# A change to a kernel

A Trainium2 kernel in Tile for eight cores. Each change is traced through the code before it is run; then its result is given, and at the end why.

## The inputs

From the reference program:

~~~python
D_MODEL = 1024
BATCH = 1
SEQ = 1024
DEPTH = 1
CHUNK = 64
MIX_WIDTH = D_MODEL
ATTN_WIDTH = MIX_WIDTH // 2
N_HEADS = 8
HEAD_DIM = ATTN_WIDTH // N_HEADS
POOL_WIDTH = MIX_WIDTH - ATTN_WIDTH
POOL_WINDOWS = (2, 4, 8, 16)
N_POOL_GROUPS = len(POOL_WINDOWS)
POOL_GROUP = POOL_WIDTH // N_POOL_GROUPS
IN_WIDTH = 3 * ATTN_WIDTH + N_HEADS + POOL_WIDTH
D_FF = -(-(8 * D_MODEL) // (3 * 256)) * 256
Q_BLOCK = 128
EPS = 1e-6
kernel_name = "fox_pool_hybrid_block"
_drawn_inputs = setup_float32
def setup_float32(seed: int = 0) -> dict:
    key = jax.random.key(0)
    ks = jax.random.split(key, 13)
    f32 = jnp.float32
    nrm = lambda k, shape, scale: jax.random.normal(k, shape, f32) * scale
    return {
        "x": jax.random.normal(ks[0], (BATCH, SEQ, D_MODEL), f32),
        "norm1_g": 1.0 + nrm(ks[1], (DEPTH, D_MODEL), 0.05),
        "w_in": nrm(ks[2], (DEPTH, D_MODEL, IN_WIDTH), D_MODEL ** -0.5),
        "b_forget": 2.0 + nrm(ks[3], (DEPTH, N_HEADS), 0.5),
        "w_pool": nrm(ks[4], (DEPTH, N_POOL_GROUPS, POOL_GROUP, POOL_GROUP), POOL_GROUP ** -0.5),
        "pool_scale": 1.0 + nrm(ks[5], (DEPTH, POOL_WIDTH), 0.1),
        "w_out": nrm(ks[6], (DEPTH, MIX_WIDTH, D_MODEL), MIX_WIDTH ** -0.5),
        "norm2_g": 1.0 + nrm(ks[7], (DEPTH, D_MODEL), 0.05),
        "w_gate": nrm(ks[8], (DEPTH, D_MODEL, D_FF), D_MODEL ** -0.5),
        "w_up": nrm(ks[9], (DEPTH, D_MODEL, D_FF), D_MODEL ** -0.5),
        "w_down": nrm(ks[10], (DEPTH, D_FF, D_MODEL), D_FF ** -0.5),
        "final_g": 1.0 + nrm(ks[11], (D_MODEL,), 0.05),
    }
def setup_float32(seed=0):
    import zlib
    import numpy as np
    out = dict(_drawn_inputs(seed))
    spreads = {}
    factors = {}
    for name, (base, spread) in spreads.items():
        noise = np.random.default_rng([zlib.crc32(name.encode()), seed]).standard_normal(out[name].shape)
        drawn = base * np.exp(spread * noise) if base else spread * noise
        out[name] = __import__('jax').numpy.asarray(drawn.astype(out[name].dtype))
    for name, factor in factors.items():
        out[name] = (out[name] * factor).astype(out[name].dtype)
    return out
def setup_inputs():
    return {k: jnp.asarray(v).astype(jnp.bfloat16) for k, v in setup_float32(0).items()}
~~~

## The kernel

This version passes the check below.

~~~python
import random
import numpy as np
import ml_dtypes
import concourse.bass as bass
from concourse import mybir
from concourse.libnrt import PhysicalAddress, get_dma_mask_from_physical, logical_to_physical_core_id
from concourse.kernels.custom_comms.mesh import tile_mesh_alltoall_device
BF = mybir.dt.bfloat16
F32 = mybir.dt.float32
ALU = mybir.AluOpType
ACT = mybir.ActivationFunctionType
AX = mybir.AxisListType
ET = mybir.EngineType
G8 = [list(range(8))]
EPS = 1e-6
NEG = -1e30
HF = 1408
NF = 11
FG = [(0, 2), (2, 2), (4, 2), (6, 2), (8, 2), (10, 1)]
def input_shard_spec():
    return {}
def _consts():
    p = np.arange(128)
    ident = np.eye(128, dtype=np.float32)
    bands = np.zeros((4, 128, 272), np.float32)
    for g, w in enumerate((2, 4, 8, 16)):
        t, s = p[:, None], p[None, :]
        inside = (t <= s) & (t >= s - w + 1)
        bands[g, :, 0:128] = inside / w - ident
        bands[g, :, 128:256] = inside / np.minimum(s + 1, w) - ident
        s16 = np.arange(16)[None, :]
        bands[g, :, 256:272] = (t - 128 >= s16 - w + 1) / w
    return bands.astype(ml_dtypes.bfloat16)
class Plan:
    LAT = {"T": 0.2, "V": 0.13, "S": 0.16, "P": 0.2, "D": 0.0}
    def __init__(self, banks, alloc, filler):
        self.ops, self.banks, self.alloc, self.filler, self.tiles = [], banks, alloc, filler, {}
        self.rank = 0
    def add(self, eng, dur, fn, r=(), w=(), ps=(), t0=0.0, lat=0.0):
        self.ops.append((eng, dur, fn, tuple(r), tuple(w), tuple(ps), t0, self.rank, lat))
    def graph(self):
        ops, n = self.ops, len(self.ops)
        deps = [set() for _ in range(n)]
        last_w, readers, self.users = {}, {}, {}
        for i, (eng, dur, fn, r, w, ps, t0, rank, lat) in enumerate(ops):
            for k in ps:
                self.users.setdefault(k, []).append(i)
            for k in r:
                if k in last_w:
                    deps[i].add(last_w[k])
                readers.setdefault(k, []).append(i)
            for k in w:
                if k in last_w:
                    deps[i].add(last_w[k])
                deps[i].update(readers.get(k, ()))
                last_w[k] = i
                readers[k] = []
            deps[i].discard(i)
        self.succ = [[] for _ in range(n)]
        for i in range(n):
            for d in deps[i]:
                self.succ[d].append(i)
        self.deps = deps
        self.tail = [0.0] * n
        for i in reversed(range(n)):
            self.tail[i] = ops[i][1] + ops[i][8] + max([self.tail[j] + self.LAT[ops[i][0]] for j in self.succ[i]], default=0.0)
    def simulate(self, prio, bucket, pe_free):
        ops, n = self.ops, len(self.ops)
        end, free = [None] * n, {"T": pe_free}
        missing = [len(d) for d in self.deps]
        ready = {i: ops[i][6] for i in range(n) if not missing[i]}
        uses_left = {k: len(u) for k, u in self.users.items()}
        uses_end = dict.fromkeys(self.users, 0.0)
        bank_of, bank_tile, order = {}, [None] * self.banks, []
        while ready:
            best = None
            for i, t in ready.items():
                eng, ps = ops[i][0], ops[i][5]
                t = max(t, free.get(eng, 0.0))
                bank = None
                if ps and ps[0] not in bank_of:
                    for b, k in enumerate(bank_tile):
                        tb = 0.0 if k is None else (None if uses_left[k] else uses_end[k] + 0.2)
                        if tb is not None and (bank is None or tb < bank[0]):
                            bank = (tb, b)
                    if bank is None:
                        continue
                    t = max(t, bank[0])
                cand = (int(t / bucket), prio[i], i, t, bank)
                if best is None or cand < best:
                    best = cand
            if best is None:
                return None
            _, _, i, t, bank = best
            eng, dur, ps = ops[i][0], ops[i][1], ops[i][5]
            if bank is not None:
                bank_of[ps[0]] = bank[1]
                bank_tile[bank[1]] = ps[0]
            order.append((i, t))
            del ready[i]
            free[eng] = end[i] = t + dur
            for k in ps:
                uses_left[k] -= 1
                uses_end[k] = max(uses_end[k], end[i])
            for j in self.succ[i]:
                missing[j] -= 1
                if not missing[j]:
                    ready[j] = max([ops[j][6]] + [end[d] + ops[d][8] + (0.06 if ops[d][0] == ops[j][0] else self.LAT[ops[d][0]]) for d in self.deps[j]])
        return max(end), order, bank_of
    def emit(self, pe_free=0.0, tries=300):
        self.graph()
        n, rng, best = len(self.ops), random.Random(7), None
        for step in range(tries):
            a, b, noise = rng.choice((0.0, 0.5, 1.0, 2.0, 4.0)), rng.choice((0.1, 0.25, 0.5)), (rng.choice((0.3, 1.0, 3.0)) if step > 15 else 0.0)
            prio = [a * 4.0 * self.ops[i][7] - self.tail[i] + noise * rng.random() for i in range(n)]
            got = self.simulate(prio, b, pe_free)
            if got is not None and (best is None or got[0] < best[0]):
                best = got
        _, order, bank_of = best
        print("PLANBEST", best[0])
        pe = pe_free
        for i, t in order:
            eng, dur, fn, r, w, ps, t0, rank, lat = self.ops[i]
            for k in ps:
                if k not in self.tiles:
                    self.tiles[k] = self.alloc(k, bank_of[k])
            if eng == "T":
                self.filler(t - pe)
                pe = t + dur
            fn()
        return best[0]
def on_chip(arm):
    rank = arm.logical % 8
    phys = [logical_to_physical_core_id(arm.logical - rank + r, arm.node_id_4, trn_type="TRN2") for r in range(8)]
    return rank, phys
def send_to_root(tc, dst, src, more):
    with tc.collective(replica_groups=G8, shared_outs=[dst], sems=2 + more) as cc:
        passed = cc.remote_sem_update_broadcast(cc.sems[2]).ins if more else None
        for arm in tc.SwitchCoreId([ET.Pool], n=256):
            rank, phys = on_chip(arm)
            masks = [get_dma_mask_from_physical(p, phys[0]) for p in phys]
            pa = PhysicalAddress.from_phys(phys[0])
            cc.remote_dma(dst[:, rank, :], src, remote_sem=cc.sems[rank // 4], pid=pa.pnc, routing_id=pa.rid, dma_engine_mask=masks[rank])
            if rank == 0:
                for h in range(2):
                    cc.wait_inc(cc.sems[h], sum(bin(m).count("1") for m in masks[4 * h:4 * h + 4]), acquire=[dst[:, 4 * h:4 * h + 4, :]])
        if more:
            cc.wait_inc(cc.sems[2], passed.remote_sem_inc(), acquire=[dst])
def send_to_partner(tc, dst, src):
    with tc.collective(replica_groups=G8, shared_outs=[dst], sems=2) as cc:
        passed = cc.remote_sem_update_broadcast(cc.sems[1]).ins
        for arm in tc.SwitchCoreId([ET.Pool], n=256):
            rank, phys = on_chip(arm)
            mask = get_dma_mask_from_physical(phys[rank], phys[rank ^ 1])
            pa = PhysicalAddress.from_phys(phys[rank ^ 1])
            cc.remote_dma(dst, src, remote_sem=cc.sems[0], pid=pa.pnc, routing_id=pa.rid, dma_engine_mask=mask)
            cc.wait_inc(cc.sems[0], bin(mask).count("1"), acquire=[dst])
        cc.wait_inc(cc.sems[1], passed.remote_sem_inc(), acquire=[dst])
def kernel(tc, ins, outs):
    nc = tc.nc
    bands_d = nc.inline_tensor(_consts(), name="cst_bands")
    pid = nc.sync.partition_id()
    x, w_in, w_out = ins["x"], ins["w_in"], ins["w_out"]
    V, S, T, P = nc.vector, nc.scalar, nc.tensor, nc.gpsimd
    with (
        tc.sbuf_pool(name="sb", bufs=1) as sb,
        tc.sbuf_pool(name="wk", bufs=2) as wk,
        tc.manual_schedule(engines={ET.SP, ET.PE, ET.Activation, ET.DVE}),
        tc.psum_pool(name="one", bufs=1) as pso,
        tc.psum_pool(name="fill", bufs=1) as psf,
        nc.allow_non_contiguous_dma(reason="column slices of the weights"),
    ):
        tile = lambda name, shape, dt: sb.tile(shape, dt, name=name)
        cb = tile("cb", [128, 384], BF)
        cf = tile("cf", [128, 256], F32)
        band = tile("band", [128, 272], BF)
        vt = tile("vt", [8, 128], BF)
        bfor = tile("bfor", [128, 1], BF)
        psc = tile("psc", [128, 1], BF)
        fing = tile("fing", [128, 1024], BF)
        g2b = tile("g2b", [128, 1024], BF)
        xown = tile("xown", [128, 1024], BF)
        xres = [tile(f"xres{h}", [128, 1024], BF) for h in range(2)]
        wuv = tile("wuv", [128, 8, 193], BF)
        wqk = tile("wqk", [128, 8, 128], BF)
        wpl = tile("wpl", [128, 64], BF)
        wo = [tile(f"wo{c}", [128, 8, 512], BF) for c in range(2)]
        wgu = [tile(f"wgu{i}", [128, 2, 8, n * 128], BF) for i, (_, n) in enumerate(FG)]
        wd = [tile(f"wd{c}", [128, NF, 512], BF) for c in range(2)]
        ident, m_qk, m_kq = cb[:, 0:128], cb[:, 128:256], cb[:, 256:384]
        D = nc.sync.dma_start
        wi = w_in[0].rearrange("(k p) c -> p k c", p=128)
        D(out=xown[:], in_=x[0, bass.ds(pid * 128, 128), :])
        D(out=vt[:], in_=ins["norm1_g"].rearrange("o (k p) -> (o k) p", p=128))
        D(out=wuv[:, :, 128:192], in_=wi[:, :, bass.ds(pid * 64 + 1024, 64)])
        D(out=wuv[:, :, 0:128], in_=wi[:, :, bass.ds((pid // 2) * 128 + 1544, 128)])
        D(out=wuv[:, :, 192:193], in_=wi[:, :, bass.ds(pid + 1536, 1)])
        D(out=wqk[:, :, 0:64], in_=wi[:, :, bass.ds(pid * 64, 64)])
        D(out=wqk[:, :, 64:128], in_=wi[:, :, bass.ds(pid * 64 + 512, 64)])
        D(out=bfor[:], in_=ins["b_forget"][0:1, bass.ds(pid, 1)].to_broadcast([128, 1]))
        S.preload_act_table_set("natural_log_exp_and_others")
        zz = tile("zz", [128, 512], BF)
        g1c = tile("g1c", [128, 8], F32)
        zero4 = tile("zero4", [128, 4], F32)
        epsc = tile("epsc", [128, 1], F32)
        qm = tile("qm", [67, 1024], BF)
        km = tile("km", [67, 1024], BF)
        hl = tile("hl", [128, 8, 3], BF)
        uv = tile("uv", [128, 8, 193], BF)
        bfor32 = tile("bfor32", [128, 1], F32)
        psc32 = tile("psc32", [128, 1], F32)
        hT = sb.tile([128, 2, 8, 4, 128], BF, name="hT", tag="hT")
        hsrc = tile("hsrc", [128, 2, 4, 128], BF)
        xs = tile("xs", [128, 1024], BF)
        zf, lf, cum, cneg, negp, negq, az, ee, ll = [tile(n, [128, 8], F32) for n in "zf lf cum cneg negp negq az ee ll".split()]
        negm = tile("negm", [128, 8], BF)
        pt = tile("pt", [128, 8, 1024], BF)
        at = tile("at", [128, 8, 64], BF)
        pooled = tile("pooled", [128, 1024], BF)
        ms = [tile(f"ms{h}", [128, 4, 2, 128], BF) for h in range(2)]
        mr = [tile(f"mr{h}", [128, 8, 128], BF) for h in range(2)]
        st = tile("st", [128, 16], F32)
        y = [tile(f"y{h}", [128, 1024], F32) for h in range(2)]
        yg = [tile(f"yg{h}", [128, 1024], F32) for h in range(2)]
        yb = [tile(f"yb{h}", [128, 1024], BF) for h in range(2)]
        h2T = [tile(f"h2T{h}", [128, 8, 128], BF) for h in range(2)]
        aT = [tile(f"aT{h}", [128, NF, 128], BF) for h in range(2)]
        pb = [tile(f"pb{h}", [128, 1024], BF) for h in range(2)]
        rb = [tile(f"rb{h}", [128, 1024], BF) for h in range(2)]
        ob = [tile(f"ob{h}", [128, 1024], BF) for h in range(2)]
        og = []
        V.memset(zz[:], 0.0)
        V.memset(cb[:, 0:128], 1.0)
        V.memset(cb[:, 128:384], 0.0)
        V.memset(cf[:, 0:128], 1.0)
        V.memset(cf[:, 128:256], -1.0)
        P.memset(epsc[:], EPS)
        sel = lambda t, op, fill, sign: P.affine_select(out=t, in_=t, pattern=[[-sign, 128]], compare_op=op, fill=fill, base=0, channel_multiplier=sign)
        sel(cb[:, 0:128], ALU.is_equal, 0.0, 1)
        sel(cb[:, 128:256], ALU.is_ge, NEG, 1)
        sel(cb[:, 256:384], ALU.is_ge, NEG, -1)
        sel(cf[:, 0:128], ALU.is_gt, 0.0, 1)
        P.memset(uv[:, :, 192:193], 1.0)
        P.memset(hl[:, :, 0:1], 1.0)
        P.memset(zero4[:], 0.0)
        V.memset(qm[64:67, :], 1.0)
        V.memset(qm[64:65, :], 0.0)
        fill = psf.tile([128, 512], F32, name="fill")
        def fill_pe(n):
            for _ in range(n):
                T.matmul(fill[:], zz[:, 0:128], zz[:], start=True, stop=True)
        fill_pe(9)
        pl = Plan(7, lambda k, b: pso.tile([128, 512], F32, name=k, tag=f"bank{b}"), lambda gap: fill_pe(int(max(0.0, gap) * 0.6 / 0.3)))
        tl = pl.tiles
        def rsqrt(out, tmp, in_):
            S.activation(tmp, in_, ACT.Ln, bias=epsc[:in_.shape[0]])
            S.activation(out, tmp, ACT.Exp, scale=-0.5)
        def square_sum(dst, src):
            junk = sb.tile([128, 1024], BF, name="junk", tag="junk")
            S.activation(junk[:src.shape[0], :src.shape[1]], src, ACT.Square, scale=1.0 / 32.0, accum_out=dst)
        def norm_rows():
            square_sum(st[:, 0:1], xown[:])
            rsqrt(st[:, 1:2], st[:, 2:3], st[:, 0:1])
            V.tensor_scalar(xs[:], xown[:], st[:, 1:2], None, ALU.mult)
            t = pso.tile([128, 512], F32, name="tp", tag="bank0")[:].bitcast(BF)
            for k in range(8):
                T.transpose(t[:, k * 128:(k + 1) * 128], xs[:, k * 128:(k + 1) * 128], ident)
            t3 = t.rearrange("p (h k s) -> p h k s", h=2, k=4)
            V.tensor_copy(hsrc[:, 0], t3[:, 0])
            S.copy(hsrc[:, 1], t3[:, 1])
            with tc.collective(replica_groups=G8, shared_outs=[hT[:]], sems=2) as cc:
                for h in range(2):
                    cc.remote_dma_broadcast_einops(hT[:, h].rearrange("p r k s -> p r (k s)"), hsrc[:, h].rearrange("p k s -> p (k s)"), remote_sem=cc.sems[h], repeat="R p f -> S p R f")
                for h in range(2):
                    cc.wait_inc(cc.sems[h], 16, acquire=[hT[:, h]])
        def gains(name, w, dur, arrive, on_pool):
            for k in range(8):
                e, E = ("P", P) if k in on_pool else ("V", V)
                pl.add(e, dur * (4 if e == "P" else 1), (lambda k, E: lambda: E.tensor_scalar(w[:, k, :], w[:, k, :], g1c[:, k:k + 1], None, ALU.mult))(k, E), r=["g1"], w=[f"{name}{k}"], t0=arrive)
        def proj_uvf(c):
            def mm(kh):
                p = tl[f"pv{c}"]
                for jj in range(2):
                    for k in range(4):
                        T.matmul(p[:, jj * 193:(jj + 1) * 193], hT[:, kh, 2 * c + jj, k, :], wuv[:, 4 * kh + k, :], start=(kh == 0 and k == 0 and jj == 0), stop=(kh == 1 and k == 3 and jj == 1))
            def p3():
                return tl[f"pv{c}"][:, 0:386].rearrange("p (j c) -> p j c", j=2)
            c2 = slice(2 * c, 2 * c + 2)
            for kh in range(2):
                pl.add("T", 0.82, (lambda kh: lambda: mm(kh))(kh), r=[f"hT{kh}"] + [f"wuv{4 * kh + k}" for k in range(4)] + ([f"pv{c}_0"] if kh else []), w=[f"pv{c}_{kh}"], ps=[f"pv{c}"])
            dep = [f"pv{c}_1"]
            pl.add("V", 0.13, lambda: V.tensor_scalar(zf[:, c2], p3()[:, :, 192], bfor32[:], None, ALU.add), r=dep + ["bfor"], w=[f"zf{c}"], ps=[f"pv{c}"])
            pl.add("S", 0.37, lambda: S.copy(uv[:, c2, 0:192], p3()[:, :, 0:192]), r=dep, w=[f"uv{c}"], ps=[f"pv{c}"])
        def proj_qk(c):
            sl = slice(c * 256, (c + 1) * 256)
            def mm(kh):
                p = tl[f"pq{c}"][:, 0:256].rearrange("p (r f) -> p r f", r=2)
                for k in range(4):
                    T.matmul(p, wqk[:, 4 * kh + k, :], hT[:, kh, 2 * c:2 * c + 2, k, :], start=(kh == 0 and k == 0), stop=(kh == 1 and k == 3))
            for kh in range(2):
                pl.add("T", 0.55, (lambda kh: lambda: mm(kh))(kh), r=[f"hT{kh}"] + [f"wqk{4 * kh + k}" for k in range(4)] + ([f"pq{c}_0"] if kh else []), w=[f"pq{c}_{kh}"], ps=[f"pq{c}"])
            pl.add("V", 0.33, lambda: V.tensor_scalar(qm[0:64, sl], tl[f"pq{c}"][0:64, 0:256], 0.125, None, ALU.mult), r=[f"pq{c}_1"], w=[f"q{c}"], ps=[f"pq{c}"])
            pl.add("S", 0.27, lambda: S.copy(km[0:64, sl], tl[f"pq{c}"][64:128, 0:256]), r=[f"pq{c}_1"], w=[f"k{c}"], ps=[f"pq{c}"])
        def decay(c):
            c2 = slice(2 * c, 2 * c + 2)
            pl.add("V", 0.07, lambda: V.scalar_tensor_tensor(az[:, c2], zf[:, c2], -1.0, zf[:, c2], ALU.mult, ALU.min), r=[f"zf{c}"], w=[f"az{c}"])
            pl.add("S", 0.1, lambda: S.activation(ee[:, c2], az[:, c2], ACT.Exp), r=[f"az{c}"], w=[f"ee{c}"])
            pl.add("S", 0.1, lambda: S.activation(ll[:, c2], ee[:, c2], ACT.Ln, bias=1.0), r=[f"ee{c}"], w=[f"ll{c}"])
            pl.add("V", 0.07, lambda: V.scalar_tensor_tensor(lf[:, c2], zf[:, c2], 0.0, ll[:, c2], ALU.min, ALU.subtract), r=[f"zf{c}", f"ll{c}"], w=[f"lf{c}"])
            pl.add("V", 0.07, lambda: V.tensor_tensor_scan(cum[:, c2], lf[:, c2], zero4[:, 0:2], 0.0 if c == 0 else cum[:, 2 * c - 1:2 * c], ALU.add, ALU.add), r=[f"lf{c}"] + ([f"cum{c - 1}"] if c else []), w=[f"cum{c}"])
            def mm():
                p = tl[f"pc{c}"]
                T.matmul(p[:, 0:2], cf[:, 0:128], lf[:, c2], start=True, stop=False)
                T.matmul(p[:, 0:2], cf[:, 128:256], cum[:, c2], start=False, stop=True)
            pl.add("T", 0.3, mm, r=[f"lf{c}", f"cum{c}"], w=[f"pc{c}"], ps=[f"pc{c}"])
            pl.add("V", 0.07, lambda: V.tensor_copy(hl[:, c2, 1], tl[f"pc{c}"][:, 0:2]), r=[f"pc{c}"], w=[f"hi{c}"], ps=[f"pc{c}"])
            pl.add("V", 0.07, lambda: V.tensor_tensor(hl[:, c2, 2], tl[f"pc{c}"][:, 0:2], hl[:, c2, 1], ALU.subtract), r=[f"pc{c}", f"hi{c}"], w=[f"lo{c}"], ps=[f"pc{c}"])
            pl.add("V", 0.07, lambda: V.tensor_copy(cneg[:, c2], tl[f"pc{c}"][:, 0:2]), r=[f"pc{c}"], w=[f"cn{c}"], ps=[f"pc{c}"])
            def rows():
                for j in range(2):
                    T.matmul(tl[f"pr{c}"][64:67, j * 128:(j + 1) * 128], hl[:, 2 * c + j, :], ident, start=True, stop=True)
            pl.add("T", 0.15, rows, r=[f"hi{c}", f"lo{c}"], w=[f"pr{c}"], ps=[f"pr{c}"])
            pl.add("S", 0.27, lambda: S.copy(km[64:67, c * 256:(c + 1) * 256], tl[f"pr{c}"][64:67, 0:256]), r=[f"pr{c}"], w=[f"kc{c}"], ps=[f"pr{c}"])
        def pass1(c):
            for i in (2 * c, 2 * c + 1):
                n = 128 * (i + 1)
                parts = [(0, n)] if n <= 512 else [(0, 512), (512, n)]
                for b, (lo, hi) in enumerate(parts):
                    key = f"s1_{i}_{b}"
                    last = hi == n
                    def mm(key=key, lo=lo, hi=hi, last=last, i=i):
                        s1 = tl[key]
                        T.matmul(s1[:, 0:hi - lo], qm[:, i * 128:(i + 1) * 128], km[:, lo:hi], start=True, stop=not last)
                        if last:
                            T.matmul(s1[:, hi - lo - 128:hi - lo], ident, m_qk, start=False, stop=True)
                    ks = [f"{a}{cc}" for cc in range(lo // 256, (hi + 255) // 256) for a in ("k", "kc")]
                    pl.add("T", (hi - lo + 128 * last) * 0.00053, mm, r=[f"q{c}", f"qr{c}"] + ks, w=[key], ps=[key])
                    dst = negm[:, i:i + 1] if len(parts) == 1 else (negp, negq)[b][:, i:i + 1]
                    pl.add("V", 0.07 + (hi - lo) / 960, (lambda dst, key, m: lambda: V.tensor_reduce(dst, tl[key][:, 0:m], AX.X, ALU.max, negate=True))(dst, key, hi - lo), r=[key], w=[f"ng{i}" if len(parts) == 1 else f"ng{i}_{b}"], ps=[key])
                if len(parts) == 2:
                    pl.add("V", 0.07, (lambda i: lambda: V.tensor_tensor(negm[:, i:i + 1], negp[:, i:i + 1], negq[:, i:i + 1], ALU.min))(i), r=[f"ng{i}_0", f"ng{i}_1"], w=[f"ng{i}"])
            def rows():
                for j in range(2):
                    T.matmul(tl[f"pm{c}"][64:65, j * 128:(j + 1) * 128], negm[:, 2 * c + j:2 * c + j + 1], ident, start=True, stop=True)
            pl.add("T", 0.15, rows, r=[f"ng{2 * c}", f"ng{2 * c + 1}"], w=[f"pm{c}"], ps=[f"pm{c}"])
            pl.add("V", 0.33, lambda: V.tensor_copy(qm[64:65, c * 256:(c + 1) * 256], tl[f"pm{c}"][64:65, 0:256]), r=[f"pm{c}"], w=[f"qr{c}"], ps=[f"pm{c}"])
        def pass2(c):
            for j in range(2 * c + 2):
                lo, hi = max(j * 128, c * 256), (c + 1) * 256
                diag = j >= 2 * c
                key = f"s2_{c}_{j}"
                def mm(key=key, lo=lo, hi=hi, diag=diag, j=j):
                    s2 = tl[key]
                    T.matmul(s2[:, 0:hi - lo], km[0:65, j * 128:(j + 1) * 128], qm[0:65, lo:hi], start=True, stop=not diag)
                    if diag:
                        T.matmul(s2[:, 0:128], ident, m_kq, start=False, stop=True)
                pl.add("T", (hi - lo + 128 * diag) * 0.00053, mm, r=[f"q{c}", f"qr{c}", f"k{j // 2}", f"kc{j // 2}"], w=[key], ps=[key])
                pl.add("S", 0.145 + (hi - lo) * 0.00083, (lambda key, lo, hi, j: lambda: S.activation(pt[:, j, lo:hi], tl[key][:, 0:hi - lo], ACT.Exp, bias=cneg[:, j:j + 1]))(key, lo, hi, j), r=[key, f"cn{j // 2}"], w=[f"pt{c}_{j}"], ps=[key])
        def pv_out(c):
            for i in (2 * c, 2 * c + 1):
                def mm(i=i):
                    o = tl[f"po{c}"][:, (i % 2) * 65:(i % 2 + 1) * 65]
                    for j in range(i + 1):
                        T.matmul(o, pt[:, j, i * 128:(i + 1) * 128], uv[:, j, 128:193], start=(j == 0), stop=(j == i))
                pl.add("T", 0.036 * (i + 1), mm, r=[f"pt{c}_{j}" for j in range(i + 1)] + [f"uv{cc}" for cc in range(c + 1)], w=[f"po{c}_{i}"], ps=[f"po{c}"])
            o3 = lambda: tl[f"po{c}"][:, 0:130].rearrange("p (j c) -> p j c", j=2)
            c2 = slice(2 * c, 2 * c + 2)
            rc = sb.tile([128, 2], F32, name=f"rc{c}")
            dep = [f"po{c}_{2 * c}", f"po{c}_{2 * c + 1}"]
            pl.add("V", 0.08, lambda: V.reciprocal(rc[:], o3()[:, :, 64]), r=dep, w=[f"rc{c}"], ps=[f"po{c}"])
            pl.add("V", 0.2, lambda: V.tensor_tensor(at[:, c2, :], o3()[:, :, 0:64], rc[:].unsqueeze(2).to_broadcast([128, 2, 64]), ALU.mult), r=dep + [f"rc{c}"], w=[f"at{c}"], ps=[f"po{c}"])
            def tp():
                t = tl[f"ta{c}"][:].bitcast(BF)
                for j in range(2):
                    T.transpose(t[0:64, j * 128:(j + 1) * 128], at[:, 2 * c + j, :], ident)
            pl.add("T", 0.15, tp, r=[f"at{c}"], w=[f"ta{c}"], ps=[f"ta{c}"])
            pl.add("V", 0.2, lambda: V.tensor_copy(ms[c // 2][0:64, 2 * (c % 2):2 * (c % 2) + 2, 0, :], tl[f"ta{c}"][:].bitcast(BF)[0:64, 0:256].rearrange("p (s f) -> p s f", s=2)), r=[f"ta{c}"], w=[f"ms{c}"], ps=[f"ta{c}"])
        def pool(c):
            def mm():
                pp = tl[f"pp{c}"]
                for jj in range(2):
                    j = 2 * c + jj
                    b = band[:, 128:256] if j == 0 else band[:, 0:128]
                    T.matmul(pp[:, jj * 128:(jj + 1) * 128], uv[:, j, 0:128], b, start=True, stop=(j == 0))
                    if j:
                        T.matmul(pp[:, jj * 128:jj * 128 + 16], uv[:, j - 1, 0:128], band[:, 256:272], start=False, stop=True)
            sl = slice(c * 256, (c + 1) * 256)
            pl.add("T", 0.25, mm, r=[f"uv{c}"] + ([f"uv{c - 1}"] if c else []), w=[f"pp{c}"], ps=[f"pp{c}"], t0=16.0)
            pl.add("S", 0.27, lambda: S.copy(pooled[:, sl], tl[f"pp{c}"][:, 0:256]), r=[f"pp{c}"], w=[f"pd{c}"], ps=[f"pp{c}"])
            pl.add("T", 0.15, lambda: T.matmul(tl[f"pw{c}"][64:128, 0:256], wpl[:], pooled[:, sl], start=True, stop=True), r=[f"pd{c}"], w=[f"pw{c}"], ps=[f"pw{c}"])
            pl.add("V", 0.35, lambda: V.tensor_scalar(ms[c // 2][64:128, 2 * (c % 2):2 * (c % 2) + 2, 0, :], tl[f"pw{c}"][64:128, 0:256].rearrange("p (s f) -> p s f", s=2), psc32[64:128, :], None, ALU.mult), r=[f"pw{c}", "psc"], w=[f"mp{c}"], ps=[f"pw{c}"])
        def exchange(h):
            def swap():
                for b in range(2):
                    V.tensor_copy(ms[h][:, :, 1, b * 64:(b + 1) * 64], ms[h][:, :, 0, (1 - b) * 64:(2 - b) * 64])
            pl.add("V", 0.3, swap, r=[f"{a}{c}" for c in (2 * h, 2 * h + 1) for a in ("ms", "mp")], w=[f"msx{h}"])
            pl.add("P", 0.3, lambda: tile_mesh_alltoall_device(tc, mr[h][:], ms[h][:].rearrange("p q b f -> p (q b) f"), "R p S f -> S p R f", replica_groups=G8), r=[f"msx{h}"], w=[f"mr{h}"], lat=2.0)
        def out_proj(h):
            for c in range(2):
                cs = slice(c * 512, (c + 1) * 512)
                for q in range(4):
                    def mm(c=c, q=q):
                        for r in (2 * q, 2 * q + 1):
                            T.matmul(tl[f"py{h}_{c}"][:], mr[h][:, r, :], wo[c][:, r, :], start=(r == 0), stop=(r == 7))
                    pl.add("T", 0.53, mm, r=[f"mr{h}", f"wo{c}"] + ([f"py{h}_{c}_{q - 1}"] if q else []), w=[f"py{h}_{c}_{q}"], ps=[f"py{h}_{c}"])
                pl.add("V", 0.6, (lambda c, cs: lambda: V.tensor_tensor(y[h][:, cs], tl[f"py{h}_{c}"][:], xres[h][:, cs], ALU.add))(c, cs), r=[f"py{h}_{c}_3"], w=[f"y{h}_{c}"], ps=[f"py{h}_{c}"])
                pl.add("S", 0.62, (lambda c, cs: lambda: square_sum(st[:, 4 + 6 * h + c:5 + 6 * h + c], y[h][:, cs]))(c, cs), r=[f"y{h}_{c}"], w=[f"sq{h}_{c}"])
            o = 4 + 6 * h
            pl.add("V", 0.07, lambda: V.tensor_tensor(st[:, o + 2:o + 3], st[:, o:o + 1], st[:, o + 1:o + 2], ALU.add), r=[f"sq{h}_0", f"sq{h}_1"], w=[f"sqs{h}"])
            pl.add("S", 0.29, lambda: rsqrt(st[:, o + 3:o + 4], st[:, o + 4:o + 5], st[:, o + 2:o + 3]), r=[f"sqs{h}"], w=[f"r2{h}"])
            for c in range(2):
                cs = slice(c * 512, (c + 1) * 512)
                pl.add("V", 0.6, (lambda cs: lambda: V.scalar_tensor_tensor(yb[h][:, cs], y[h][:, cs], st[:, o + 3:o + 4], g2b[:, cs], ALU.mult, ALU.mult))(cs), r=[f"r2{h}", f"y{h}_{c}"], w=[f"yb{h}_{c}"])
                def tp(c=c):
                    t = tl[f"t2{h}_{c}"][:].bitcast(BF)
                    for k in range(4):
                        T.transpose(t[:, k * 128:(k + 1) * 128], yb[h][:, (4 * c + k) * 128:(4 * c + k + 1) * 128], ident)
                pl.add("T", 0.28, tp, r=[f"yb{h}_{c}"], w=[f"t2{h}_{c}"], ps=[f"t2{h}_{c}"])
                pl.add("S", 0.48, (lambda c: lambda: S.copy(h2T[h][:, 4 * c:4 * c + 4, :], tl[f"t2{h}_{c}"][:].bitcast(BF)[:, 0:512].rearrange("p (k s) -> p k s", k=4)))(c), r=[f"t2{h}_{c}"], w=[f"h2T{h}_{c}"], ps=[f"t2{h}_{c}"])
        def gate_up(h):
            for i, (f0, n) in enumerate(FG):
                key = f"gu{h}_{i}"
                nn = n * 128
                for g in range(2):
                    for f in range(n):
                        def mm(key=key, g=g, f=f, i=i, nn=nn):
                            for k in range(8):
                                T.matmul(tl[key][:, g * 256 + f * 128:g * 256 + (f + 1) * 128], wgu[i][:, g, k, f * 128:(f + 1) * 128], h2T[h][:, k, :], start=(k == 0), stop=(k == 7))
                        pl.add("T", 0.53, mm, r=[f"h2T{h}_0", f"h2T{h}_1", f"wgu{i}"], w=[f"{key}_{g}_{f}"], ps=[key])
                eg = sb.tile([128, 256], F32, name=f"eg{i}", tag=f"eg{i % 2}")
                sg = sb.tile([128, 256], F32, name=f"sg{i}", tag=f"sg{i % 2}")
                tg = f"e{i % 2}"
                pl.add("S", 0.15 + nn * 0.00083, (lambda key, nn, eg: lambda: S.activation(eg[:, 0:nn], tl[key][:, 0:nn], ACT.Exp, scale=-1.0))(key, nn, eg), r=[f"{key}_0_{f}" for f in range(n)], w=[f"eg{i % 2}"], ps=[key])
                ek, sk = f"eg{i % 2}", f"sg{i % 2}"
                pl.add("V", 0.06 + nn / 1920, (lambda nn, eg: lambda: V.tensor_scalar(eg[:, 0:nn], eg[:, 0:nn], 3e38, 1.0, ALU.min, ALU.add))(nn, eg), r=[ek], w=[ek])
                pl.add("S", 0.15 + nn * 0.00083, (lambda nn, eg: lambda: S.activation(eg[:, 0:nn], eg[:, 0:nn], ACT.Ln))(nn, eg), r=[ek], w=[ek])
                pl.add("S", 0.15 + nn * 0.00083, (lambda nn, eg: lambda: S.activation(eg[:, 0:nn], eg[:, 0:nn], ACT.Exp, scale=-1.0))(nn, eg), r=[ek], w=[ek])
                pl.add("V", 0.07 + nn / 960, (lambda key, nn, eg, sg: lambda: V.tensor_tensor(sg[:, 0:nn], tl[key][:, 0:nn], eg[:, 0:nn], ALU.mult))(key, nn, eg, sg), r=[ek], w=[sk], ps=[key])
                pl.add("V", 0.07 + nn / 960, (lambda key, nn, sg, f0, n: lambda: V.tensor_tensor(aT[h][:, f0:f0 + n, :].rearrange("p f s -> p (f s)"), tl[key][:, 256:256 + nn], sg[:, 0:nn], ALU.mult))(key, nn, sg, f0, n), r=[f"sg{i % 2}"] + [f"{key}_1_{f}" for f in range(n)], w=[f"a{h}_{i}"], ps=[key])
        def down(h):
            o = 4 + 6 * h
            for c in range(2):
                cs = slice(c * 512, (c + 1) * 512)
                prev = []
                for i, (f0, n) in enumerate(FG):
                    def mm(c=c, f0=f0, n=n):
                        for f in range(f0, f0 + n):
                            T.matmul(tl[f"pd{h}_{c}"][:], aT[h][:, f, :], wd[c][:, f, :], start=(f == 0), stop=(f == NF - 1))
                    pl.add("T", 0.264 * n, mm, r=[f"a{h}_{i}", f"wd{c}"] + prev, w=[f"pd{h}_{c}_{i}"], ps=[f"pd{h}_{c}"])
                    prev = [f"pd{h}_{c}_{i}"]
                e = ("V", 0.6, V.tensor_copy) if c else ("S", 0.48, S.copy)
                pl.add(e[0], e[1], (lambda c, cs, cp: lambda: cp(pb[h][64:128, cs], tl[f"pd{h}_{c}"][64:128, :]))(c, cs, e[2]), r=prev, w=[f"pb{h}_{c}"], ps=[f"pd{h}_{c}"])
                pl.add("V", 0.6, (lambda c, cs: lambda: V.tensor_tensor(y[h][0:64, cs], tl[f"pd{h}_{c}"][0:64, :], y[h][0:64, cs], ALU.add))(c, cs), r=prev, w=[f"y{h}_{c}"], ps=[f"pd{h}_{c}"])
            pl.add("P", 0.3, lambda: send_to_partner(tc, rb[h][0:64, :], pb[h][64:128, :]), r=[f"pb{h}_0", f"pb{h}_1"], w=[f"rb{h}"], lat=1.6)
            for c in range(2):
                cs = slice(c * 512, (c + 1) * 512)
                pl.add("V", 0.6, (lambda cs: lambda: V.tensor_tensor(y[h][0:64, cs], y[h][0:64, cs], rb[h][0:64, cs], ALU.add))(cs), r=[f"rb{h}"], w=[f"y{h}_{c}"])
                pl.add("S", 0.62, (lambda c, cs: lambda: square_sum(st[0:64, o + c:o + c + 1], y[h][0:64, cs]))(c, cs), r=[f"y{h}_{c}"], w=[f"sq{h}_{c}"])
                pl.add("V", 0.6, (lambda cs: lambda: V.tensor_tensor(yg[h][0:64, cs], y[h][0:64, cs], fing[0:64, cs], ALU.mult))(cs), r=[f"y{h}_{c}"], w=[f"yg{h}_{c}"])
            pl.add("V", 0.07, lambda: V.tensor_tensor(st[0:64, o + 2:o + 3], st[0:64, o:o + 1], st[0:64, o + 1:o + 2], ALU.add), r=[f"sq{h}_0", f"sq{h}_1"], w=[f"sqs{h}"])
            pl.add("S", 0.29, lambda: rsqrt(st[0:64, o + 3:o + 4], st[0:64, o + 4:o + 5], st[0:64, o + 2:o + 3]), r=[f"sqs{h}"], w=[f"r2{h}"])
            pl.add("V", 0.3, lambda: V.tensor_scalar(ob[h][0:64, 0:512], yg[h][0:64, 0:512], st[0:64, o + 3:o + 4], None, ALU.mult), r=[f"yg{h}_0", f"r2{h}"], w=[f"ob{h}_0"])
            pl.add("S", 0.55, lambda: S.mul(ob[h][0:64, 512:1024], yg[h][0:64, 512:1024], st[0:64, o + 3:o + 4]), r=[f"yg{h}_1", f"r2{h}"], w=[f"ob{h}_1"])
            def finish():
                if not og:
                    og.append(sb.tile([128, 8, 1024], BF, name="og", tag="hT"))
                slot = og[0][64 * h:64 * h + 64]
                send_to_root(tc, slot, ob[h][0:64, :], h == 0)
                with tc.If(pid == 0):
                    od = outs[0][0, 512 * h:512 * h + 512, :].rearrange("(r f) d -> f r d", r=8)
                    for q in range(2):
                        nc.sync.dma_start(out=od[:, 4 * q:4 * q + 4, :], in_=slot[:, 4 * q:4 * q + 4, :])
            pl.add("P", 0.3, finish, r=[f"ob{h}_0", f"ob{h}_1"], w=[f"out{h}"], lat=6.0)
        def load(key, fn, gate, arrive):
            pl.add("D", 0.4, fn, r=gate, w=[key], lat=arrive)
        norm_rows()
        pl.add("T", 0.1, lambda: T.transpose(tl["tg"][:].bitcast(BF)[:, 0:8], vt[0:8, :], ident[0:8, 0:8]), w=["tg"], ps=["tg"], t0=5.8)
        pl.add("V", 0.08, lambda: V.tensor_copy(g1c[:], tl["tg"][:].bitcast(BF)[:, 0:8]), r=["tg"], w=["g1"], ps=["tg"])
        gains("wuv", wuv, 0.18, 7.4, (7,))
        gains("wqk", wqk, 0.16, 9.0, (6, 7))
        pl.add("V", 0.07, lambda: V.tensor_copy(bfor32[:], bfor[:]), w=["bfor"], t0=9.6)
        for h in range(2):
            pl.add("P", 0.1, lambda: None, w=[f"hT{h}"], t0=(11.2, 14.2)[h])
        def small_loads():
            D(out=band[:], in_=bands_d[bass.ds(pid // 2, 1), :, :].rearrange("o p f -> (o p) f"))
            D(out=psc[64:128, :], in_=ins["pool_scale"].rearrange("o (c u) -> (o c) u", u=1)[bass.ds(pid * 64, 64), :])
            D(out=wpl[:], in_=ins["w_pool"][0].rearrange("g c d -> c g d")[:, bass.ds(pid // 2, 1), bass.ds((pid % 2) * 64, 64)].rearrange("c o d -> c (o d)"))
            for h in range(2):
                D(out=xres[h][0:64, :], in_=x[0, bass.ds(pid * 64 + 512 * h, 64), :])
                D(out=xres[h][64:128, :], in_=x[0, bass.ds((pid // 2) * 128 - (pid % 2) * 64 + (64 + 512 * h), 64), :])
            D(out=g2b[:], in_=ins["norm2_g"][0:1, :].to_broadcast([128, 1024]))
        small_loads()
        wov = w_out[0].rearrange("(a r p) n -> a p r n", a=2, p=64)
        for c in range(2):
            for a in range(2):
                D(out=wo[c][64 * a:64 * a + 64], in_=wov[a, :, :, c * 512:(c + 1) * 512])
        half = (pid % 2) * HF
        def load_gu(i):
            f0, n = FG[i]
            for g, name in enumerate(("w_gate", "w_up")):
                D(out=wgu[i][:, g], in_=ins[name][0].rearrange("(k p) f -> p k f", p=128)[:, :, bass.ds(half + f0 * 128, n * 128)])
        def load_d(c):
            wv = ins["w_down"][0][bass.ds(half, HF), :].rearrange("(f p) n -> p f n", p=128)
            D(out=wd[c][:], in_=wv[:, :, c * 512:(c + 1) * 512])
            if c == 0:
                D(out=fing[:], in_=ins["final_g"].rearrange("(o d) -> o d", o=1).to_broadcast([128, 1024]))
        for i in range(6):
            load_gu(i)
        for c in range(2):
            load_d(c)
        pl.add("V", 0.07, lambda: V.tensor_copy(psc32[64:128, :], psc[64:128, :]), w=["psc"], t0=17.0)
        for c in range(4):
            pl.rank = c
            proj_uvf(c)
            proj_qk(c)
            decay(c)
            pass1(c)
            pass2(c)
            pv_out(c)
            pool(c)
            if c % 2:
                exchange(c // 2)
        for h in range(2):
            pl.rank = 4 + h
            out_proj(h)
            gate_up(h)
            down(h)
        pl.emit(pe_free=7.0)
~~~

## The check

Each version is built for the chip and then run in the instruction-level simulator with its race detector on. The run must end, and the outputs must be finite and agree with the reference within bounds. A version can fail by a data race, a semaphore race, a deadlock, NaN or inf, wrong values, a read of memory that it has not written, or a refusal by the build. The simulator fills memory that was never written with NaN and refuses most reads of bytes that still belong to an earlier tile. Tile gives a tile its slot at its first write; tiles of one tag take their slots in the order in which the code first writes them, while other ready work may be reordered; a deadlock over slots is found when the kernel is built. The race detector takes semaphore waits and drains, with what follows from them, as order. Queue order serves between TensorE's matmuls and transposes, except in the row-tile case below; on another engine it does not order a compute instruction's write after an earlier compute instruction's read, whatever the distance. It also counts as data races, when nothing orders them, two engines on one PSUM bank and 32-partition quadrant, reads included; two matmuls from different row tiles of one tiling mode into one bank and quadrant; and two Pool instructions in which different Q7 cores both read or both write the same 16 partitions, the cores being counted from each operand's start partition. A wait on an engine's compute instruction covers its earlier compute instructions. Most reads of SBUF or PSUM bytes last written under another tensor's name are refused, padding included.

## Change 1, to the kernel above

~~~diff
--- before.py
+++ after.py
@@ -32,7 +32,7 @@
         bands[g, :, 256:272] = (t - 128 >= s16 - w + 1) / w
     return bands.astype(ml_dtypes.bfloat16)
 class Plan:
-    LAT = {"T": 0.2, "V": 0.13, "S": 0.16, "P": 0.2, "D": 0.0}
+    LAT = {"T": 0.2, "V": 0.13, "S": 0.16, "P": 0.2, "D": 0.0, "O": 0.2}
     def __init__(self, banks, alloc, filler):
         self.ops, self.banks, self.alloc, self.filler, self.tiles = [], banks, alloc, filler, {}
         self.rank = 0
@@ -210,25 +210,24 @@
         bfor32 = tile("bfor32", [128, 1], F32)
         psc32 = tile("psc32", [128, 1], F32)
         hT = sb.tile([128, 2, 8, 4, 128], BF, name="hT", tag="hT")
-        hsrc = tile("hsrc", [128, 2, 4, 128], BF)
-        xs = tile("xs", [128, 1024], BF)
+        hsrc = sb.tile([128, 2, 4, 128], BF, name="hsrc", tag="yg")
+        xs = sb.tile([128, 1024], BF, name="xs", tag="xs")
         zf, lf, cum, cneg, negp, negq, az, ee, ll = [tile(n, [128, 8], F32) for n in "zf lf cum cneg negp negq az ee ll".split()]
         negm = tile("negm", [128, 8], BF)
         pt = tile("pt", [128, 8, 1024], BF)
         at = tile("at", [128, 8, 64], BF)
-        pooled = tile("pooled", [128, 1024], BF)
         ms = [tile(f"ms{h}", [128, 4, 2, 128], BF) for h in range(2)]
         mr = [tile(f"mr{h}", [128, 8, 128], BF) for h in range(2)]
         st = tile("st", [128, 16], F32)
         y = [tile(f"y{h}", [128, 1024], F32) for h in range(2)]
-        yg = [tile(f"yg{h}", [128, 1024], F32) for h in range(2)]
-        yb = [tile(f"yb{h}", [128, 1024], BF) for h in range(2)]
+        yg = []
+        yb = [sb.tile([128, 1024], BF, name=f"yb{h}", tag=f"yb{h}") for h in range(2)]
         h2T = [tile(f"h2T{h}", [128, 8, 128], BF) for h in range(2)]
         aT = [tile(f"aT{h}", [128, NF, 128], BF) for h in range(2)]
         pb = [tile(f"pb{h}", [128, 1024], BF) for h in range(2)]
         rb = [tile(f"rb{h}", [128, 1024], BF) for h in range(2)]
-        ob = [tile(f"ob{h}", [128, 1024], BF) for h in range(2)]
-        og = []
+        ob = []
+        og = tile("og", [128, 8, 1024], BF)
         V.memset(zz[:], 0.0)
         V.memset(cb[:, 0:128], 1.0)
         V.memset(cb[:, 128:384], 0.0)
@@ -375,6 +374,7 @@
                     T.transpose(t[0:64, j * 128:(j + 1) * 128], at[:, 2 * c + j, :], ident)
             pl.add("T", 0.15, tp, r=[f"at{c}"], w=[f"ta{c}"], ps=[f"ta{c}"])
             pl.add("V", 0.2, lambda: V.tensor_copy(ms[c // 2][0:64, 2 * (c % 2):2 * (c % 2) + 2, 0, :], tl[f"ta{c}"][:].bitcast(BF)[0:64, 0:256].rearrange("p (s f) -> p s f", s=2)), r=[f"ta{c}"], w=[f"ms{c}"], ps=[f"ta{c}"])
+        pooled = sb.tile([128, 1024], BF, name="pooled", tag="xs")
         def pool(c):
             def mm():
                 pp = tl[f"pp{c}"]
@@ -451,28 +451,27 @@
                 e = ("V", 0.6, V.tensor_copy) if c else ("S", 0.48, S.copy)
                 pl.add(e[0], e[1], (lambda c, cs, cp: lambda: cp(pb[h][64:128, cs], tl[f"pd{h}_{c}"][64:128, :]))(c, cs, e[2]), r=prev, w=[f"pb{h}_{c}"], ps=[f"pd{h}_{c}"])
                 pl.add("V", 0.6, (lambda c, cs: lambda: V.tensor_tensor(y[h][0:64, cs], tl[f"pd{h}_{c}"][0:64, :], y[h][0:64, cs], ALU.add))(c, cs), r=prev, w=[f"y{h}_{c}"], ps=[f"pd{h}_{c}"])
+            def late_tiles():
+                yg.append(sb.tile([128, 1024], F32, name=f"yg{h}", tag="yg"))
+                ob.append(sb.tile([128, 1024], BF, name=f"ob{h}", tag=f"yb{h}"))
+            pl.add("P", 0.0, late_tiles, r=[f"y{h}_0"], w=[f"late{h}"])
             pl.add("P", 0.3, lambda: send_to_partner(tc, rb[h][0:64, :], pb[h][64:128, :]), r=[f"pb{h}_0", f"pb{h}_1"], w=[f"rb{h}"], lat=1.6)
             for c in range(2):
                 cs = slice(c * 512, (c + 1) * 512)
                 pl.add("V", 0.6, (lambda cs: lambda: V.tensor_tensor(y[h][0:64, cs], y[h][0:64, cs], rb[h][0:64, cs], ALU.add))(cs), r=[f"rb{h}"], w=[f"y{h}_{c}"])
                 pl.add("S", 0.62, (lambda c, cs: lambda: square_sum(st[0:64, o + c:o + c + 1], y[h][0:64, cs]))(c, cs), r=[f"y{h}_{c}"], w=[f"sq{h}_{c}"])
-                pl.add("V", 0.6, (lambda cs: lambda: V.tensor_tensor(yg[h][0:64, cs], y[h][0:64, cs], fing[0:64, cs], ALU.mult))(cs), r=[f"y{h}_{c}"], w=[f"yg{h}_{c}"])
+                pl.add("V", 0.6, (lambda cs: lambda: V.tensor_tensor(yg[h][0:64, cs], y[h][0:64, cs], fing[0:64, cs], ALU.mult))(cs), r=[f"y{h}_{c}", f"late{h}"], w=[f"yg{h}_{c}"])
             pl.add("V", 0.07, lambda: V.tensor_tensor(st[0:64, o + 2:o + 3], st[0:64, o:o + 1], st[0:64, o + 1:o + 2], ALU.add), r=[f"sq{h}_0", f"sq{h}_1"], w=[f"sqs{h}"])
             pl.add("S", 0.29, lambda: rsqrt(st[0:64, o + 3:o + 4], st[0:64, o + 4:o + 5], st[0:64, o + 2:o + 3]), r=[f"sqs{h}"], w=[f"r2{h}"])
             pl.add("V", 0.3, lambda: V.tensor_scalar(ob[h][0:64, 0:512], yg[h][0:64, 0:512], st[0:64, o + 3:o + 4], None, ALU.mult), r=[f"yg{h}_0", f"r2{h}"], w=[f"ob{h}_0"])
             pl.add("S", 0.55, lambda: S.mul(ob[h][0:64, 512:1024], yg[h][0:64, 512:1024], st[0:64, o + 3:o + 4]), r=[f"yg{h}_1", f"r2{h}"], w=[f"ob{h}_1"])
             def finish():
-                if not og:
-                    og.append(sb.tile([128, 8, 1024], BF, name="og", tag="hT"))
-                slot = og[0][64 * h:64 * h + 64]
+                slot = og[64 * h:64 * h + 64]
                 send_to_root(tc, slot, ob[h][0:64, :], h == 0)
-                with tc.If(pid == 0):
-                    od = outs[0][0, 512 * h:512 * h + 512, :].rearrange("(r f) d -> f r d", r=8)
-                    for q in range(2):
-                        nc.sync.dma_start(out=od[:, 4 * q:4 * q + 4, :], in_=slot[:, 4 * q:4 * q + 4, :])
-            pl.add("P", 0.3, finish, r=[f"ob{h}_0", f"ob{h}_1"], w=[f"out{h}"], lat=6.0)
-        def load(key, fn, gate, arrive):
-            pl.add("D", 0.4, fn, r=gate, w=[key], lat=arrive)
+                od = outs[0][0, 512 * h:512 * h + 512, :].rearrange("(r f) d -> f r d", r=8)
+                for q in range(2):
+                    nc.sync.dma_start(out=od[:, 4 * q:4 * q + 4, :], in_=slot[:, 4 * q:4 * q + 4, :])
+            pl.add("O", 3.2, finish, r=[f"ob{h}_0", f"ob{h}_1"], w=[f"out{h}"], lat=4.0)
         norm_rows()
         pl.add("T", 0.1, lambda: T.transpose(tl["tg"][:].bitcast(BF)[:, 0:8], vt[0:8, :], ident[0:8, 0:8]), w=["tg"], ps=["tg"], t0=5.8)
         pl.add("V", 0.08, lambda: V.tensor_copy(g1c[:], tl["tg"][:].bitcast(BF)[:, 0:8]), r=["tg"], w=["g1"], ps=["tg"])
@@ -491,7 +490,7 @@
             D(out=g2b[:], in_=ins["norm2_g"][0:1, :].to_broadcast([128, 1024]))
         small_loads()
         wov = w_out[0].rearrange("(a r p) n -> a p r n", a=2, p=64)
-        for c in range(2):
+        def load_o(c):
             for a in range(2):
                 D(out=wo[c][64 * a:64 * a + 64], in_=wov[a, :, :, c * 512:(c + 1) * 512])
         half = (pid % 2) * HF
@@ -504,11 +503,30 @@
             D(out=wd[c][:], in_=wv[:, :, c * 512:(c + 1) * 512])
             if c == 0:
                 D(out=fing[:], in_=ins["final_g"].rearrange("(o d) -> o d", o=1).to_broadcast([128, 1024]))
-        for i in range(6):
-            load_gu(i)
-        for c in range(2):
-            load_d(c)
+        def load(key, dur, fn, gate):
+            pl.add("D", dur, fn, r=gate, w=[key], lat=2.0, t0=16.0)
+        def gate(h, dst):
+            pl.add("V", 0.07, lambda: V.tensor_copy(dst, mr[h][0:1, 0, 0:1]), r=[f"mr{h}"], w=[f"gate{h}"])
+            return [f"gate{h}"]
+        def early_loads():
+            for c in range(2):
+                load(f"wo{c}", 3.2, (lambda c: lambda: load_o(c))(c), [])
+            for i in range(2):
+                load(f"wgu{i}", 3.2, (lambda i: lambda: load_gu(i))(i), [])
+        def loads_after(h):
+            if h == 0:
+                g = gate(0, wgu[2][0:1, 0, 0, 0:1])
+                for i in (2, 3):
+                    load(f"wgu{i}", 3.2, (lambda i: lambda: load_gu(i))(i), g)
+            else:
+                g = gate(1, wgu[4][0:1, 0, 0, 0:1])
+                for i in (4, 5):
+                    load(f"wgu{i}", 3.2 if i == 4 else 1.6, (lambda i: lambda: load_gu(i))(i), g)
+                for c in range(2):
+                    load(f"wd{c}", 4.8, (lambda c: lambda: load_d(c))(c), g)
         pl.add("V", 0.07, lambda: V.tensor_copy(psc32[64:128, :], psc[64:128, :]), w=["psc"], t0=17.0)
+        early_loads()
+        pl.add("P", 4.0, lambda: P.memset(og[:].bitcast(F32), 0.0), w=["og"], t0=15.0)
         for c in range(4):
             pl.rank = c
             proj_uvf(c)
@@ -520,6 +538,7 @@
             pool(c)
             if c % 2:
                 exchange(c // 2)
+                loads_after(c // 2)
         for h in range(2):
             pl.rank = 4 + h
             out_proj(h)
~~~

### Trace

1. Diff, in order.
 - `LAT` gains engine "O" for the planner.
 - `hsrc` moves to tag "yg" and `xs` to tag "xs". `pooled` leaves its own slot and is later made under tag "xs".
 - `yg` and `ob` become empty lists. `yb{h}` gets tag `yb{h}`. `og` becomes its own tile [128, 8, 1024] BF instead of using tag "hT".
 - `late_tiles` makes `yg{h}` (tag "yg") and `ob{h}` (tag `yb{h}`). The `yg` writes read key `late{h}`.
 - `finish` loses `tc.If(pid == 0)` and becomes an "O" operation of 3.2.
 - Loads of `wo`, `wgu`, `wd` and `fing` become planned "D" operations. `gate` copies one element of `mr{h}` into `wgu[2]` or `wgu[4]`.
 - Pool memsets `og` to zero. `early_loads` and `loads_after` are called.

2. Space. `og` adds 16384 bytes per partition. Savings are 4096 (one `yg`), 2048 (`hsrc`), 2048 (`pooled`) and 4096 (`ob`), so net growth is 4096. The margin must be summed, padding to 32 bytes.
 - First group: `cb` 768, `cf` 1024, `band` 544, `vt` 256, `bfor` and `psc` 64, `fing` 2048, `g2b` 2048, `xown` 2048, `xres` 4096, `wuv` 3104, `wqk` 2048, `wpl` 128, `wo` 16384, `wgu` 5·8192+4096 = 45056, `wd` 22528. Sum 102144.
 - Second group: `zz` 1024, `g1c`/`zero4`/`epsc` 96, `qm`+`km` 4096, `hl` 64, `uv` 3104, `bfor32`+`psc32` 64, `hT` 16384, tag yg 4096, tag xs 2048, nine small tiles 288, `negm` 32, `pt` 16384, `at` 1024, `ms` 4096, `mr` 4096, `st` 64, `y` 8192, yb tags 4096, `h2T` 4096, `aT` 5632, `pb`+`rb` 8192, `og` 16384, `junk` 2048, `rc` 128, `eg`+`sg` 4096. Sum 109824.
 - Total 211968. The Trainium skill's SBUF page gives 224 less 16 KiB of DMA scratch, about 208 KiB. The sum fits by about 850 bytes. Whether `tile_mesh_alltoall_device` allocates SBUF is not printed.

3. Tag "xs". `xs` is first written in `norm_rows` and last read by the eight transposes there. `pooled` is first written by `S.copy(pooled[:, sl], ...)` at emit, after those transposes in program order. The slot hand-over has no cycle.

4. Tags `yb{h}`. `yb{h}` is read by the `t2` transposes, whose copies feed `h2T`, then `gate_up`, then `down`, then `ob{h}`. Every reader of `yb{h}` is emitted before the first write of `ob{h}`.

5. Tag "yg", one slot: `hsrc`, `yg0`, `yg1`. The broadcast of `hsrc` feeds `hT` and so is long past. Question: may `yg1` be written before `yg0`'s last reader in the manual queues? No planner key links them. `yg0` is read by `ob0_0` (DVE) and `ob0_1` (Activation). A write of `yg1` ahead of `ob0_0` on DVE would wait for ever.
 - The TensorE work of `down` is 2·11·0.264 = 5.8 per half. Rank adds 4·a in favour of h=0. After `rb0` come the adds, squares, `rsqrt` and `ob0`, about 3.5. `rb1` can come only after `down(1)`, about 5.8 later, when h=0 leads.
 - With a = 0 the two halves could interleave, since their tails match. That plan brings both `ob` late and together, and the serial "O" operations of 3.2 each make it longer. `emit` keeps the shortest of 300, which favours a staggered plan with `ob0` first. Not proven, but the likely order is safe.

6. `yg[h]` indexing needs `late0` before `late1`. Each reads `y{h}_0` as written by `down(h)`. The same stagger puts h=0 first, and `late{h}` precedes the `yg` write by key. `ob{h}` depends on `yg{h}_*`, so its list entry exists.

7. Loads against readers. `out_proj` reads `wo{c}`, `gate_up` reads `wgu{i}` and `down` reads `wd{c}`. All those keys now have a writer added earlier in plan order: `early_loads()` before the loop, `loads_after` inside it, readers after it. So each DMA is emitted before its matmuls. `fing` comes with `wd0`. Its reader follows `rb{h}`, which follows `pb{h}_0`, which reads `wd0`. Closed for both halves.

8. Gates. `V.tensor_copy(wgu[2][0:1, 0, 0, 0:1], mr[0][0:1, 0, 0:1])` is [1,1] to [1,1] on partition 0, BF to BF. The following DMA overwrites that element, and Tile orders write after write. `mr0` is written by the all-to-all before the read (`r=[f"mr{h}"]`).
 - Can the queue stall in a cycle? SP waits for `mr0`, and later `mr1`; neither exchange needs a later `wgu` or `wd` load. On DVE the gate sits after `msx0` in a topological order, the same on all cores. Every peer therefore sends before it blocks.

9. SP order against `finish`. The output DMAs of `finish` wait on SP. `ob0` needs `wd0`, `wd1` and all of `wgu`, so every load is emitted ahead of them.

10. `og` memset and `finish`. `finish` does not read key "og". Could the memset be emitted after it and wipe results? The planner takes the earliest time bucket first, and the memset is ready at 15.0 with Pool nearly idle. `finish` cannot be ready before the down projection. The memset is therefore emitted first, and Tile sees a real write of `og` before the collective.

11. A peer's remote write against root's memset. `shared_outs=[dst]` names the slot, so the collective comes after the memset in Tile's order, and the collective's ready signals make peers wait. In the earlier version the same mechanism had to cover the old `hT` readers on root, because `og` used that slot. Its lines are not printed.

12. Removed `If`. Non-root cores now read `og` too. Only root's `og` receives data; the others hold zeros from the memset, so no unwritten bytes are read. `send_to_root` for h=1 acquires only in the rank 0 arm, but no peer writes the other cores' slots. On root both halves are acquired, as before. Formerly only core 0 wrote `outs[0]`, so the judged result is core 0's, and core 0 writes the same two DMAs per half.

13. Memset legality. `og[:].bitcast(F32)` is [128, 8, 512] in SBUF on Pool with aligned elements. The next Pool work touches other tiles or waits by semaphore.

14. PSUM. Keys and banks are unchanged. Accumulating tiles such as `pd{h}_{c}` open only once `wd{c}` has arrived, so no bank is held for a late `wd{c}`. If one try returned `None`, others remain.

15. Weighing. No certain fault appears. The riskiest new access is the first write of `yg1` into the slot that `yg0` still holds. It is closed in practice by rank order and by the choice `got[0] < best[0]`. Next is the space margin of about 850 bytes, then the unkeyed memset, closed by `t0=15.0`. The forecast is a pass. If it fails, a slot deadlock or a space refusal comes first.

Verdict before the run: it passes the check (chance of passing: 75 in 100).

### Result

The version passed the check.

## Why change 1 passed

A near version read memory that it had not written, or went out of bounds:

~~~text
concourse.bass_interp.WorkerFailure: Worker process crashed during simulation: 2 (exit code 1), 3 (exit code 1), 4 (exit code 1), 5 (exit code 1), 8 (exit code 1)
Worker 2 raised RuntimeError: Attempt to read data for sbuf tensor og_1847 (id: 112) accessed memory that's potentially conflicting with
- hT_153 (line 212, id: 40)
(The other workers' errors are in this exception's `raised`, and on stderr.)
~~~

From that version to this one (the hunks that bear on the fault; 3 others are left out):

~~~diff
--- before.py
+++ after.py
@@ -211,23 +211,22 @@
         psc32 = tile("psc32", [128, 1], F32)
         hT = sb.tile([128, 2, 8, 4, 128], BF, name="hT", tag="hT")
-        hsrc = tile("hsrc", [128, 2, 4, 128], BF)
-        xs = tile("xs", [128, 1024], BF)
+        hsrc = sb.tile([128, 2, 4, 128], BF, name="hsrc", tag="yg")
+        xs = sb.tile([128, 1024], BF, name="xs", tag="xs")
         zf, lf, cum, cneg, negp, negq, az, ee, ll = [tile(n, [128, 8], F32) for n in "zf lf cum cneg negp negq az ee ll".split()]
         negm = tile("negm", [128, 8], BF)
         pt = tile("pt", [128, 8, 1024], BF)
         at = tile("at", [128, 8, 64], BF)
-        pooled = tile("pooled", [128, 1024], BF)
         ms = [tile(f"ms{h}", [128, 4, 2, 128], BF) for h in range(2)]
         mr = [tile(f"mr{h}", [128, 8, 128], BF) for h in range(2)]
         st = tile("st", [128, 16], F32)
         y = [tile(f"y{h}", [128, 1024], F32) for h in range(2)]
-        yg = [tile(f"yg{h}", [128, 1024], F32) for h in range(2)]
-        yb = [tile(f"yb{h}", [128, 1024], BF) for h in range(2)]
+        yg = []
+        yb = [sb.tile([128, 1024], BF, name=f"yb{h}", tag=f"yb{h}") for h in range(2)]
         h2T = [tile(f"h2T{h}", [128, 8, 128], BF) for h in range(2)]
         aT = [tile(f"aT{h}", [128, NF, 128], BF) for h in range(2)]
         pb = [tile(f"pb{h}", [128, 1024], BF) for h in range(2)]
         rb = [tile(f"rb{h}", [128, 1024], BF) for h in range(2)]
-        ob = [tile(f"ob{h}", [128, 1024], BF) for h in range(2)]
-        og = []
+        ob = []
+        og = tile("og", [128, 8, 1024], BF)
         V.memset(zz[:], 0.0)
         V.memset(cb[:, 0:128], 1.0)
@@ -463,7 +467,5 @@
             pl.add("S", 0.55, lambda: S.mul(ob[h][0:64, 512:1024], yg[h][0:64, 512:1024], st[0:64, o + 3:o + 4]), r=[f"yg{h}_1", f"r2{h}"], w=[f"ob{h}_1"])
             def finish():
-                if not og:
-                    og.append(sb.tile([128, 8, 1024], BF, name="og", tag="hT"))
-                slot = og[0][64 * h:64 * h + 64]
+                slot = og[64 * h:64 * h + 64]
                 send_to_root(tc, slot, ob[h][0:64, :], h == 0)
                 od = outs[0][0, 512 * h:512 * h + 512, :].rearrange("(r f) d -> f r d", r=8)
@@ -525,4 +527,5 @@
         pl.add("V", 0.07, lambda: V.tensor_copy(psc32[64:128, :], psc[64:128, :]), w=["psc"], t0=17.0)
         early_loads()
+        pl.add("P", 4.0, lambda: P.memset(og[:].bitcast(F32), 0.0), w=["og"], t0=15.0)
         for c in range(4):
             pl.rank = c
~~~

The risky place is `finish`. It lost `with tc.If(pid == 0):`, so every core now copies `slot` to `outs[0]`. `send_to_root` addresses its data only to `phys[0]`, so the seven other cores read an `og` that no peer fills.

Two lines keep that read legal. `og = tile("og", [128, 8, 1024], BF)` gives `og` its own bytes, and `P.memset(og[:].bitcast(F32), 0.0)` writes all 16384 bytes per partition under that name. The planner readies the memset at `t0=15.0`, long before `finish`, whose reads carry no `og` key.

The near version also lacked the `If`, but took `og` from tag "hT" and had no memset. Its message names that pair: a read of `og_1847` met bytes of `hT_153`. The workers listed are likely non-root cores; the message does not map them. The deciding rule is the check's: most reads of SBUF or PSUM bytes last written under another tensor's name are refused, this read of `og` among them.

The original kernel also put `og` on the "hT" slot. There the `If` kept non-root cores from reading it, and root's bytes arrived by the collective. Sharing "yg", "xs" and `yb{h}` frees 12288 of the 16384 bytes for a separate tile; the other 4096 come out of space that was free, which leaves about 850 bytes by the printed tiles.

On a chip. No chip run of this version is shown, and a pass in the simulator leaves that open.

The trace in hindsight. The forecast was right, and by the real cause. Step 12 decided it: non-root cores read `og`, and "the others hold zeros from the memset". Step 10 supplied the order of that memset. One remark is too strong: step 14 says that banks are unchanged, but only the PSUM keys and the count of seven banks are, since `simulate` chooses each key's bank again from the new times. The sum in step 2 recounts to 102144 + 109824 = 211968, which is under the page's about 208 KiB.

Step 2 left open whether `tile_mesh_alltoall_device` takes SBUF, and the result settles that the build fits. Steps 5 and 6 rested on a guess at the planner's chosen order; the pass shows that this plan neither deadlocked over "yg" nor misindexed the lists. Step 11 rested on unprinted collective lines, and step 12 inferred that core 0's output is the one judged.

To carry over. When a core guard around a read of a collective's destination is removed, check on each core that receives nothing who writes those bytes under that tile's name first, above all if the tile shares a slot by tag.
